# A change to a kernel

A Trainium2 kernel in raw Bass. Each change is traced through the code before it is run; then its result is given, and at the end why.

## The inputs

From the reference program:

~~~python
D_MODEL = 1024
BATCH = 1
SEQ = 1024
DEPTH = 2
GRID_W = 64
CTX_LEN = 256
N_MIXERS = 2
D_INNER = D_MODEL
HEAD_DIM = 64
N_HEADS = D_INNER // HEAD_DIM
N_FGROUPS = 8
FGROUP_DIM = D_INNER // N_FGROUPS
LORA_DECAY = 64
LORA_ICLR = 64
LORA_VRES = 32
N_DIR = 2
N_TSHIFT = 6
N_FOURIER = (DEPTH + 1) // 2
N_RWKV = DEPTH // 2
RMS_EPS = 1e-6
GN_EPS = 64e-5
kernel_name = "fnet_rwkv7_sandwich_adaln_prefix_trunk"
_drawn_inputs = setup_inputs
def setup_inputs(seed: int = 0) -> dict:
    key = jax.random.key(seed)
    ks = iter(jax.random.split(key, 40))
    nrm = lambda shape, s: jax.random.normal(next(ks), shape, jnp.float32) * s
    nv = max(N_RWKV - 1, 0)
    return {
        "x": nrm((BATCH, SEQ, D_MODEL), 1.0),
        "c": nrm((BATCH, D_MODEL), 1.0),
        "ctx": nrm((BATCH, CTX_LEN, D_MODEL), 1.0),
        "c_ctx": nrm((D_MODEL,), 1.0),
        "mod_w": nrm((DEPTH, D_MODEL, 3 * D_MODEL), D_MODEL ** -0.5),
        "mod_b": nrm((DEPTH, 3 * D_MODEL), 0.02),
        "norm_pre": 1.0 + nrm((DEPTH, D_MODEL), 0.05),
        "norm_post": 1.0 + nrm((DEPTH, D_MODEL), 0.05),
        "f_w_in": nrm((N_FOURIER, D_MODEL, 2 * D_INNER), D_MODEL ** -0.5),
        "f_w_mix": nrm((N_FOURIER, N_FGROUPS, FGROUP_DIM, FGROUP_DIM), FGROUP_DIM ** -0.5),
        "f_b_mix": nrm((N_FOURIER, D_INNER), 0.02),
        "f_w_out": nrm((N_FOURIER, D_INNER, D_MODEL), D_INNER ** -0.5),
        "r_mu": jax.random.uniform(next(ks), (N_RWKV, N_TSHIFT, D_MODEL), jnp.float32),
        "r_w_in": nrm((N_RWKV, 4, D_MODEL, D_INNER), D_MODEL ** -0.5),
        "r_w0": jax.random.uniform(next(ks), (N_RWKV, N_DIR, D_INNER), jnp.float32, minval=-3.0, maxval=0.5),
        "r_w1": nrm((N_RWKV, N_DIR, D_MODEL, LORA_DECAY), D_MODEL ** -0.5),
        "r_w2": nrm((N_RWKV, N_DIR, LORA_DECAY, D_INNER), 0.5 * LORA_DECAY ** -0.5),
        "r_a0": nrm((N_RWKV, N_DIR, D_INNER), 0.5),
        "r_a1": nrm((N_RWKV, N_DIR, D_MODEL, LORA_ICLR), D_MODEL ** -0.5),
        "r_a2": nrm((N_RWKV, N_DIR, LORA_ICLR, D_INNER), LORA_ICLR ** -0.5),
        "r_v0": nrm((nv, D_INNER), 0.5),
        "r_v1": nrm((nv, D_MODEL, LORA_VRES), D_MODEL ** -0.5),
        "r_v2": nrm((nv, LORA_VRES, D_INNER), LORA_VRES ** -0.5),
        "r_k_k": 1.0 + nrm((N_RWKV, D_INNER), 0.1),
        "r_k_a": 1.0 + nrm((N_RWKV, D_INNER), 0.1),
        "r_r_k": nrm((N_RWKV, N_HEADS, HEAD_DIM), 0.1),
        "r_ln_w": 1.0 + nrm((N_RWKV, D_INNER), 0.05),
        "r_ln_b": nrm((N_RWKV, D_INNER), 0.01),
        "r_w_out": nrm((N_RWKV, D_INNER, D_MODEL), D_INNER ** -0.5),
    }
def setup_inputs(seed=0):
    import zlib
    import numpy as np
    out = dict(_drawn_inputs(seed))
    spreads = {}
    factors = {'f_b_mix': 3.676, 'r_ln_w': 2.852, 'r_ln_b': 40.768}
    for name, (base, spread) in spreads.items():
        noise = np.random.default_rng([zlib.crc32(name.encode()), seed]).standard_normal(out[name].shape)
        drawn = base * np.exp(spread * noise) if base else spread * noise
        out[name] = __import__('jax').numpy.asarray(drawn.astype(out[name].dtype))
    for name, factor in factors.items():
        out[name] = (out[name] * factor).astype(out[name].dtype)
    return out
~~~

## The kernel

This version passes the check below. Parts that the changes do not touch are left out, as marked.

~~~python
from contextlib import ExitStack
import numpy as np
import concourse.bass as bass
from concourse import mybir
F32 = mybir.dt.float32
I32 = mybir.dt.int32
AX = mybir.AxisListType.X
ALU = mybir.AluOpType
ACT = mybir.ActivationFunctionType
P = 128
D = 1024
KT = D // P
CTX = 256
LAT = 1024
T = CTX + LAT
HD = 64
LORA = 64
NDIR = 2
CH = 128
NCH = T // CH
FG = P
HALF = LAT // 2
# ... lines 23 to 33 left out
FEATS = ("kd0", "b0", "sw0", "negkk", "kd1", "b1", "sw1", "r")
# ... lines 35 to 37 left out
def build(nc, A):
    es = ExitStack()
    with es:
        held = []
        def sem(name):
            held.append(nc.alloc_semaphore(name=name))
            return held[-1]
# ... lines 45 to 49 left out
        def dram(name, shape):
            return nc.dram_tensor(name, shape, F32, kind="Internal").ap()
        x1_d = dram("x1_scratch", [LAT // P, P, D])
        ks_d = dram("ksum_scratch", [KT, P, LAT])
        bv_d = dram("bonus_scratch", [KT, P, LAT])
        gz_d = dram("gate_scratch", [KT, P, LAT])
        fe_d = dram("feature_scratch", [KT * NCH, P, NF, CH])
        ve_d = dram("v_feature_scratch", [KT, P, LAT])
        v_d = dram("v_token_scratch", [KT * NCH, P, P])
        y_d = dram("y_scratch", [LAT // P, P, NDIR, D])
        fe_v = fe_d.rearrange("(j c) p f t -> j p f c t", c=NCH)
        v_v = v_d.rearrange("(j c) s e -> j s c e", c=NCH)
        ps = es.enter_context(nc.psum_tensor("ps", [P, 8, 512], F32))
# ... lines 63 to 74 left out
        def vcol(name, i, n=1):
            return vec[:, bass.ds(VEC[name][0] + i, n)]
# ... lines 77 to 98 left out
        xt = l0.enter_context(nc.sbuf_tensor("xt", [P, KT, T], F32))
        fgo = l0.enter_context(nc.sbuf_tensor("fgo", [P, KT, T], F32))
# ... lines 101 to 108 left out
        with ExitStack() as ph:
            def sb(name, shape):
                return ph.enter_context(nc.sbuf_tensor(name, shape, F32))
# ... lines 112 to 151 left out
            with nc.Block() as block:
                @block.sync
                def _(sp):
# ... lines 155 to 185 left out
                def _(g):
# ... lines 187 to 199 left out
                def _(act):
# ... lines 201 to 247 left out
                def _(v):
# ... lines 249 to 282 left out
                    for g in range(KT):
                        lo, hi = ub[:, U0:U0 + HALF], ub[:, U0 + HALF + 1:T + 2][:, ::-1]
# ... lines 285 to 327 left out
                def _(pe):
# ... lines 329 to 408 left out
        h1 = l0.enter_context(nc.sbuf_tensor("h1", [P, KT, T], F32))
        fo = l0.enter_context(nc.sbuf_tensor("k_feats", [P, 3, NDIR, T], F32))
# ... lines 411 to 413 left out
        with ExitStack() as ph:
            def sb(name, shape):
                return ph.enter_context(nc.sbuf_tensor(name, shape, F32))
            slab = [spare[:, s * 3 * D:(s + 1) * 3 * D] for s in range(2)]
            ORDER = [t for t in range(2, NT)] + [0, 1]
# ... lines 419 to 431 left out
            cols = lambda t: slice(t * P, t * P + P)
# ... lines 433 to 435 left out
            with nc.Block() as block:
                @block.sync
                def _(sp):
# ... lines 439 to 447 left out
                def _(pe):
# ... lines 449 to 493 left out
                def _(act):
# ... lines 495 to 528 left out
                def _(g):
                    def add(n):
                        t = ORDER[n]
                        g.wait_ge(o_used, n + 1)
                        if n == 0:
                            g.wait_ge(xk_in, 16)
                        g.tensor_tensor(xk[:, t], t1[n % 2][:], xk[:, t], ALU.add).then_inc(x_ready, 1)
# ... lines 536 to 554 left out
                def _(v):
# ... lines 556 to 610 left out
                                v.scalar_tensor_tensor(wmid[:, k, :], fgo[:, k, 512:1024], vcol("mu", 4 * KT + k), h1[:, k, 512:1024],
                                                       ALU.mult, ALU.add).then_inc(wmixed, 1)
# ... lines 613 to 615 left out
        dl = fgo
        LB = [(CTX, 512), (CTX + 512, 512)]
        with ExitStack() as ph:
            def sb(name, shape):
                return ph.enter_context(nc.sbuf_tensor(name, shape, F32))
            def chunks(t):
                return t.rearrange("p (c t) -> p c t", t=CH)
            w, w2 = sb("w_slab", [P, 2, KT, P]), sb("lora_up", [P, 2, P])
            hidw = sb("lora_hidden_w", [P, T])
            unit = lambda i, n=1: flat_h0[:, i * T:(i + n) * T]
            kn, sq, hida = [unit(0), unit(1)], unit(2), unit(7)
# ... lines 627 to 645 stand in the diff
            TILES = [(3 + t // 4, t % 4 * P) for t in range(NCH)]
            MIX = {"w": 0, "a": 16, "k": 40, "v": 64, "r": 88, "g": 104}
            UPW = KT
            with nc.Block() as block:
                @block.sync
                def _(sp):
                    def load_w(i):
                        sp.dma_start(w[:, i % 2], A["rwin"][i]).then_inc(w_in[i % 2], 16)
                    def load_w2(e):
                        if e >= 2:
                            sp.wait_ge(up_mm, 3 * (e - 1))
                        sp.dma_start(w2[:, e % 2], A["w2a2"][e % KT, :, 1 - e // KT]).then_inc(w2_in[e % 2], 16)
                    def k_store(j):
# ... lines 659 to 662 left out
                        sp.dma_start(ks_d[j], ksum).then_inc(kd_st, 16)
                        sp.wait_ge(kk_steps, j * KK + KK)
                        for d in range(NDIR):
                            for h, f in enumerate((f"b{d}", f"kd{d}")):
                                sp.dma_start(fe_v[j, half(h), FEATS.index(f)], chunks(fo[half(h), 1, d])).then_inc(kk_st, 16)
                        sp.dma_start(fe_v[j, :, FEATS.index("negkk")], chunks(fo[:, 2, 0])).then_inc(kk_st, 16)
                    def v_store(j):
                        sp.wait_ge(v_out, j * 3 + 3)
                        sp.dma_start(ve_d[j], vo[j % 2][:, 0, CTX:T]).then_inc(v_st[j % 2], 16)
                        sp.wait_ge(v_rev, j * 3 + 3)
                        sp.dma_start(v_v[j], chunks(vo[j % 2][:, 1])).then_inc(v_st[j % 2], 16)
                    def sw_store(j):
# ... lines 675 to 692 stand in the diff
                        load_w2(e)
                    sp.wait_ge(hw_mm, 3)
                    load_w(0)
                    sp.wait_ge(ha_mm, 3)
                    load_w(1)
                    for j in range(1, KT):
                        sp.wait_ge(k_mm, j * 3)
                        load_w(j + 1)
                        load_w2(j + 1)
                        k_store(j - 1)
                    for j in range(KT):
                        sp.wait_ge(*((v_mm, j * 3) if j else (k_mm, KT * 3)))
                        load_w(KT + j + 1)
                        if j < KT - 1:
                            load_w2(KT + j + 1)
# ... lines 708 to 743 stand in the diff
                def _(pe):
                    def block_of(i, bank, b, a, n, src, done, mix0=None):
                        for k in range(KT):
                            if mix0 is not None:
                                pe.wait_ge(mixed, mix0 + b * KT + k + 1)
                            mm = pe.matmul(ps[:, bank, 0:n], w[:, i % 2, k, :], src[:, k, a:a + n], start=k == 0, stop=k == KT - 1)
                        mm.then_inc(done, 1)
                    def up(e, b):
                        a, n = BLK[b]
                        if b == 0:
                            pe.wait_ge(w2_in[e % 2], e // 2 * 16 + 16)
                        if e + b:
                            pe.wait_ge(up_out, e * 6 + b * 2)
                        if e == 0:
                            pe.wait_ge(ha_out, b + 1)
                        elif e == UPW:
                            pe.wait_ge(hw_out, 3)
                        for d in range(NDIR):
                            r = slice(d * LORA, (d + 1) * LORA)
                            mm = pe.matmul(ps[:, 6 + d, 0:n], w2[r, e % 2, :], (hida if e < UPW else hidw)[r, a:a + n], start=True, stop=True)
                        mm.then_inc(up_mm, 1)
                    def norm(j):
                        pe.wait_ge(k_out, j * 6 + 6)
                        if j >= 1:
                            pe.wait_ge(kk_steps, (j - 1) * KK + 6)
                        else:
                            pe.wait_ge(ha_out, 3)
                        for b, (a, n) in enumerate(BLK):
                            mm = pe.matmul(ps[:, 3 + b, 0:n], hones[:], sq[:, a:a + n], start=True, stop=True)
                        mm.then_inc(n_mm, 1)
                    def token_major(j):
                        pe.wait_ge(v_out, j * 3 + 3)
                        if j >= 1:
                            pe.wait_ge(v_rev, j * 3)
                        else:
                            pe.wait_ge(kk_steps, (KT - 1) * KK + 6)
# ... lines 780 to 789 stand in the diff
                            mm = pe.matmul(ps[:, 3 + b, :], hones[:], rk[:, b * 512:(b + 1) * 512], start=True, stop=True)
                        mm.then_inc(b_mm, 1)
                    pe.wait_ge(w_in[0], 16)
                    block_of(0, 1, 1, 0, 512, wmid, hw_mm)
                    for i, b in enumerate((2, 0)):
                        block_of(0, b, i, *BLK[b], xt, hw_mm, MIX["w"])
                    pe.wait_ge(w_in[1], 16)
                    for b, (a, n) in enumerate(BLK):
                        block_of(1, 3 + b, b, *((a, n, xt) if b else (0, n, wmid)), ha_mm, MIX["a"])
                    for j in range(KT):
                        pe.wait_ge(w_in[j % 2], j // 2 * 16 + 32)
# ... lines 801 to 809 left out
                    for j in range(KT):
                        i = KT + j
                        pe.wait_ge(w_in[i % 2], i // 2 * 16 + 32)
                        for b, (a, n) in enumerate(BLK):
                            if j:
                                up(UPW + j - 1, b)
                                pe.wait_ge(v_out, (j - 1) * 3 + b + 1)
                            else:
                                pe.wait_ge(k_out, (KT - 1) * 6 + b * 2 + 2)
                            block_of(i, b, b, a, n, xt, v_mm, None if j else MIX["v"])
                            if b == 0 and j:
# ... lines 821 to 854 stand in the diff
                        a, n = BLK[b]
                        m, j = (0, e - UPW) if e >= UPW else (1, e)
                        act.wait_ge(up_mm, e * 3 + b + 1)
                        if b == 0:
                            if m == 1 and j >= 2:
                                act.wait_ge(kk_steps, (j - 1) * KK)
                                act.wait_ge(kd_steps, (j - 2) * KD + 2)
                            elif m == 0 and j < 2:
                                act.wait_ge((kd_st, kk_st)[j], KT * 80)
                            elif m == 0:
                                act.wait_ge(sw_st[j % 2], j // 2 * 32)
                        for d in range(NDIR):
                            act.activation((sw, sa)[m][j % 2][:, d, a:a + n], ps[:, 6 + d, 0:n], ACT.Sigmoid,
                                           bias=vcol(("w0", "a0")[m], d * KT + j)).then_inc(up_out, 1)
# ... lines 869 to 902 left out
                    for j in range(KT):
                        for b, (a, n) in enumerate(BLK):
                            if j:
                                up_sigmoid(UPW + j - 1, b)
                            act.wait_ge(v_mm, j * 3 + b + 1)
                            if b == 0:
                                if j < 2:
                                    act.wait_ge(kk_steps, (KT - 1 + j) * KK)
                                else:
                                    act.wait_ge(v_st[j % 2], j // 2 * 32)
# ... lines 913 to 939 stand in the diff
                        g.wait_ge(k_out, j * 6 + 6)
                        g.wait_ge(am_ready, j * 2 + 2)
                        for d in range(NDIR):
                            g.tensor_tensor(fo[:, 0, d], kn[j % 2], fo[:, 0, d], ALU.mult).then_inc(kd_steps, 1)
                        g.wait_ge(kd_steps, j * KD + 2)
# ... lines 945 to 950 stand in the diff
                        for b, (a, n) in enumerate(blks):
                            if after is not None:
                                v.wait_ge(after, need[b])
                            o = a if out is xt else 0
                            for k in range(KT):
                                v.scalar_tensor_tensor(out[:, k, o:o + n], dl[:, k, a:a + n], vcol("mu", mu_i * KT + k), h1[:, k, a:a + n],
                                                       ALU.mult, ALU.add).then_inc(mixed, 1)
                    def k_tile(j):
# ... lines 959 to 973 left out
                        v.wait_ge(kk_steps, j * KK + 4)
                        for p_, i, o in banks:
                            count(v.scalar_tensor_tensor(o, i, nkk[:, j:j + 1], p_, ALU.mult, ALU.mult))
                        v.wait_ge(up_out, j * 6 + 6)
                        v.wait_ge(kk_steps, j * KK + 6)
                        for d in range(NDIR):
                            count(v.scalar_tensor_tensor(fo[:, 1, d], fo[:, 2, 0], -1.0, sa[j % 2][:, d], ALU.mult, ALU.mult))
                        assert n[0] == KK
                    def v_tile(j):
                        v.wait_ge(t_mm, j + 1)
                        if j >= 2:
# ... lines 985 to 1001 stand in the diff
                    mix_in(5, BLK[2:], hw_mm, (2,))
                    mix_in(1, BLK[:1], hw_mm, (3,))
                    mix_in(1, BLK[1:], ha_mm, (2, 3))
                    for j in range(KT - 2):
                        k_tile(j)
                    mix_in(2, BLK[:1], k_mm, [(KT - 1) * 3 + 1])
                    k_tile(KT - 2)
                    mix_in(2, BLK[1:], k_mm, [(KT - 1) * 3 + b for b in (2, 3)])
                    k_tile(KT - 1)
# ... lines 1011 to 1033 stand in the diff
        wl = fin.enter_context(nc.sbuf_tensor("w_last", [P, KT, D], F32))
        NL, NH = LAT // P, KT * 2
        ORDER = [t for i in range(NL // 2) for t in (NL // 2 - 1 - i, NL // 2 + i)]
        yi, y, bi, gi = ([fin.enter_context(nc.sbuf_tensor(f"{n}{r}", [P] + s, F32)) for r in range(2)] for n, s in (
            ("y_in", [NDIR, D]), ("y", [D]), ("bonus_in", [KT, P]), ("gate_in", [KT, P])))
# ... lines 1039 to 1042 left out
        def load_tile(sp, n, y_in, b_in, g_in):
            tok = slice(ORDER[n] * P, ORDER[n] * P + P)
# ... lines 1045 to 1066 left out
        with ExitStack() as ph:
            def sb(name, shape):
                return ph.enter_context(nc.sbuf_tensor(name, shape, F32))
# ... lines 1070 to 1082 left out
            with nc.Block() as block:
                @block.sync
                def _(sp):
# ... lines 1086 to 1096 left out
                def _(pe):
# ... lines 1098 to 1127 left out
                def _(act):
# ... lines 1129 to 1161 left out
                def _(g):
# ... lines 1163 to 1169 left out
                def _(v):
# ... lines 1171 to 1186 left out
                    def gate(n):
                        r = n % 2
                        for i in two:
                            half = slice(i * 4, i * 4 + 4)
                            v.wait_ge(turned, n * KT + i * 4 + 4)
                            if n >= 2:
                                v.wait_ge(b_in[r], n // 2 * 16)
                            v.tensor_tensor(gl[r][:, half], gl[r][:, half], bi[r][:, half], ALU.add).then_inc(biased, 1)
                            v.wait_ge(biased, n * 2 + i + 1)
                            if n >= 2:
                                v.wait_ge(g_in[r], n // 2 * 16)
                            v.tensor_tensor(gl[r][:, half], gl[r][:, half], gi[r][:, half], ALU.mult).then_inc(gated, 1)
# ... lines 1199 to 1217 left out
LEVELS = (2, 4, 8, 16, 32)
# ... lines 1219 to 1237 left out
def scan(nc, es, sem, ps, A, fe_d, v_d, y_d, w_last, first):
    load_tile, both_ways, head_sums, centre, squares, square_sums, deviation, inverse, by_deviation = first
    ph = es.enter_context(ExitStack())
    def sb(name, shape, dt=F32):
        return ph.enter_context(nc.sbuf_tensor(name, shape, dt))
# ... lines 1243 to 1260 left out
    SP = sb("SP", [P, NDIR, CK])
# ... lines 1262 to 1269 left out
    pa, pb, pr, psa, pst, py = (sem(n) for n in ("pe_first", "pe_second", "pe_r", "pe_sa", "pe_state", "pe_y"))
# ... lines 1271 to 1302 left out
    def pend_turn(c, rows, sub):
        lo, step = (64, 135) if sub == 0 else (130, 3)
        return E1[lng(c)][rows, lo:lo + step + 1:step]
    with nc.Block() as block:
        @block.sync
        def _(sp):
# ... lines 1309 to 1355 left out
        def _(g):
# ... lines 1357 to 1400 left out
        def _(act):
# ... lines 1402 to 1471 left out
        def _(v):
# ... lines 1473 to 1573 left out
        def _(pe):
            pairs = [(d, h) for d in range(NDIR) for h in two]
            def products(j, cc, d):
# ... lines 1577 to 1582 left out
                cols = [slice(h, h + 3) if is_lat(cc) else slice(2 * h, 3 + h, 2 - h) for h in two]
# ... lines 1584 to 1719 left out
def kernel(x, c, ctx, c_ctx, mod_w, mod_b, norm_pre, norm_post, f_w_in, f_w_mix, f_b_mix, f_w_out,
# ... lines 1721 to 1725 left out
    cols = lambda a: n(a).reshape(-1, P).T
# ... lines 1727 to 1745 left out
    low = [(t // (2 * k) == s // (2 * k)) & (s // k % 2 == 1) & (t // k % 2 == 0) for k in LEVELS]
# ... lines 1747 to 1754 left out
    up = lambda w: n(w).reshape(NDIR * LORA, KT, P).transpose(1, 0, 2)
# ... lines 1756 to 1770 left out
    A = {k: nc.dram_tensor(f"in_{k}", a.shape, F32, kind="ExternalInput").ap() for k, a in arrays.items()}
    A["out"] = nc.dram_tensor("out", [LAT // P, P, D], F32, kind="ExternalOutput").ap()
# ... lines 1773 to 1775 left out
~~~

## The check

Each version is built for the chip and then run in the instruction-level simulator with its race detector on. The run must end, and the outputs must be finite and agree with the reference within bounds. A version can fail by a data race, a semaphore race, a deadlock, NaN or inf, wrong values, a read of memory that it has not written, or a refusal by the build. The simulator fills memory that was never written with NaN and refuses most reads of bytes that still belong to an earlier tile.

## Change 1, to the kernel above

~~~diff
--- before.py
+++ after.py
@@ -627,19 +627,43 @@
             sa = [unit(3 + 2 * u, 2).rearrange("p (d t) -> p d t", d=NDIR) for u in range(2)]
             ksum = fo[:, 2, 1, 0:LAT]
             sw, vo = [fo[:, 0], fo[:, 1]], sa
-            ro, ks, vn = [unit(0), unit(1)], unit(2)[:, 0:LAT], [unit(3)[:, 0:LAT], unit(5)[:, 0:LAT]]
             rk, bv = fo[:, 2, 0, 0:LAT], fo[:, 2, 1, 0:LAT]
-            go, gs = [unit(4)[:, 0:LAT], unit(6)[:, 0:LAT]], [fo[:, 0, u, 0:LAT] for u in range(2)]
+            NPAIR = KT // 2
+            quarter = lambda t, lo, b: t[:, lo:lo + 4, CTX + 512 * b:CTX + 512 * b + 512]
+            four = lambda t: t[:, 0:2048].rearrange("p (k t) -> p k t", k=4)
+            flat2 = lambda t: t.rearrange("p d t -> p (d t)")
+            tok_r = [four(unit(0, 2)), four(flat2(fo[:, 0])), quarter(xt, 0, 1), four(unit(3, 2))]
+            tok_g = [quarter(h1, 0, 0), quarter(h1, 0, 1), quarter(h1, 4, 1), quarter(h1, 4, 0)]
+            wsum = lambda i: h1[:, 2 * i:2 * i + 2, 0:CTX]
+            wsum_k = lambda i, k: h1[:, 2 * i + k // 2, k % 2 * P:k % 2 * P + P]
+            low = lambda u, k, n=2: dl[:, 4 * u + k // 2:4 * u + (k + n) // 2, 0:CTX]
+            low_k = lambda u, k: dl[:, 4 * u + k // 2, k % 2 * P:k % 2 * P + P]
+            part = {"p1": unit(0, 2)[:, 2048:2560], "p5": unit(3, 2)[:, 2048:2560], "u2": flat2(fo[:, 0])[:, 2048:2560]}
+            ro = [[unit(7)[:, 0:LAT], unit(2)[:, 0:LAT]], [flat2(fo[:, 1])[:, i * LAT:i * LAT + LAT] for i in range(2)]]
+            kvcol = lambda i: xt[:, 4 * i:4 * i + 4, 0:CTX]
+            four_c = lambda t: t.rearrange("p (k t) -> p k t", k=4)
+            ks, vn = [kvcol(0), four_c(unit(5)[:, 0:LAT])], [kvcol(1), four_c(unit(6)[:, 0:LAT])]
+            go = [[dl[:, u * 4 + i, CTX:CTX + 512] for i in range(4)] for u in range(2)]
+            gs = [flat2(fo[:, 0])[:, i * 512:i * 512 + 512] for i in range(4)]
+            PARTS = lambda q: (1, 5, 6, 3, 7, 2, 4) if q else (1, 2, 5, 6, 3, 7, 4)
+            OUTS = lambda q: ("12", "22", "11", "21") if q else ("11", "12", "22", "21")
+            part_done = lambda q, i: q * 7 + PARTS(q).index(i) + 1
+            sum_done = lambda q, o: q * 3 + OUTS(q).index(o) + 1
+            out_done = lambda q, o: (q - NPAIR) * 4 + OUTS(q).index(o) + 1
+            KEPT = {"p1": 1, "p5": 2, "u2": 3}
+            BX, BY, BZ = (0, 5), (1, 6), (2, 7)
+            RTILE = lambda i: i // 2 + i % 2 * NPAIR
             w_in, w2_in = [sem(f"w_in{u}") for u in range(2)], [sem(f"lora_up_in{u}") for u in range(2)]
             mixed, hw_mm, ha_mm, hw_out, ha_out = (sem(n) for n in ("mixed", "lora_w_mm", "lora_a_mm", "lora_w_out", "lora_a_out"))
             up_mm, up_out, sw_st = sem("up_mm"), sem("up_out"), [sem(f"sw_stored{u}") for u in range(2)]
             k_mm, k_out, n_mm, root, am_ready, kk_steps, kd_steps, kd_st, kk_st = (sem(n) for n in (
                 "k_mm", "k_out", "kk_norm_mm", "kk_root", "k_factor_ready", "kk_steps", "kd_steps", "kd_stored", "kk_stored"))
             v_mm, v_out, t_mm, v_rev, v_st = sem("v_mm"), sem("v_out"), sem("v_turned_mm"), sem("v_turned"), [sem(f"v_stored{u}") for u in range(2)]
-            r_mm, kv_in, r_out, rkc, b_mm, b_out, b_st = (sem(n) for n in (
-                "r_mm", "kv_in", "r_out", "rk_ready", "b_mm", "b_out", "b_stored"))
+            kv_in, r_out, rkc, b_mm, b_out, b_st = [sem(f"kv_in{u}") for u in range(2)], *(sem(n) for n in ("r_out", "rk_ready", "b_mm", "b_out", "b_stored"))
             r_st = [sem(f"r_stored{u}") for u in range(2)]
-            g_mm, g_sig, g_out, g_st = sem("g_mm"), sem("g_sig"), sem("g_out"), [sem(f"g_stored{u}") for u in range(2)]
+            g_sig, g_out, g_st = sem("g_sig"), sem("g_out"), [sem(f"g_stored{u}") for u in range(2)]
+            p_mm, p_kept, p_sum, tok_ready, ws_ready, low_in = (sem("part_mm"), sem("part_kept"), sem("parts_summed"), sem("token_sums"),
+                                                                sem("weight_sums"), [sem(f"low_in{u}") for u in range(2)])
             KK, KD = 8, 3
             pair = lambda t: t.rearrange("p (b t) -> p b t", b=2)
             half = lambda h: slice(h * HD, (h + 1) * HD)
@@ -675,18 +699,28 @@
                         sp.wait_ge(up_out, (UPW + j) * 6 + 6)
                         for d in range(NDIR):
                             sp.dma_start(fe_v[j, :, FEATS.index(f"sw{d}")], chunks(sw[j % 2][:, d])).then_inc(sw_st[j % 2], 16)
-                    def load_kv(j):
-                        sp.dma_start(ks, ks_d[j]).then_inc(kv_in, 16)
-                        sp.dma_start(vn[j % 2], ve_d[j]).then_inc(kv_in, 16)
-                    def r_store(j):
-                        sp.wait_ge(r_out, j * 2 + 2)
-                        sp.dma_start(fe_v[j, :, FEATS.index("r"), 2:NCH], chunks(ro[j % 2][:, CTX:T])).then_inc(r_st[j % 2], 16)
-                    def b_store(j):
-                        sp.wait_ge(b_out, j + 1)
-                        sp.dma_start(bv_d[j], bv).then_inc(b_st, 16)
-                    def g_store(j):
-                        sp.wait_ge(g_out, j * 2 + 2)
-                        sp.dma_start(gz_d[j], go[j % 2]).then_inc(g_st[j % 2], 16)
+                    def load_kv(i):
+                        if i >= 2:
+                            sp.wait_ge(rkc, i - 1)
+                            sp.wait_ge(b_out, i - 1)
+                        sp.dma_start(ks[i % 2], four_c(ks_d[RTILE(i)])).then_inc(kv_in[i % 2], 16)
+                        sp.dma_start(vn[i % 2], four_c(ve_d[RTILE(i)])).then_inc(kv_in[i % 2], 16)
+                    def r_store(q):
+                        sp.wait_ge(p_sum, q * 3 + 3)
+                        sp.wait_ge(r_out, q + 1)
+                        for i in range(2):
+                            sp.dma_start(fe_v[q + NPAIR * i, :, FEATS.index("r"), 2:NCH], chunks(ro[q % 2][i])).then_inc(r_st[q % 2], 16)
+                    def b_store(i):
+                        sp.wait_ge(b_out, i + 1)
+                        sp.dma_start(bv_d[RTILE(i)], bv).then_inc(b_st, 16)
+                    def g_store(q, o):
+                        sp.wait_ge(g_out, out_done(q, o))
+                        b = int(o[1]) - 1
+                        sp.dma_start(gz_d[q % NPAIR + NPAIR * (int(o[0]) - 1), :, b * 512:b * 512 + 512], go[q % 2][OUTS(q).index(o)]).then_inc(g_st[q % 2], 16)
+                    def load_low(q):
+                        sp.dma_start(low(q % 2, 0, KT), A["rwin"][2 * KT + q // NPAIR * KT + NPAIR + q % NPAIR].rearrange("p (a b) e -> p a (b e)", b=2)).then_inc(low_in[q % 2], 16)
+                    def load_top(q):
+                        load_w(2 * KT + q // NPAIR * KT + q % NPAIR)
                     sp.dma_start(w[:, 0], A["w1"]).then_inc(w_in[0], 16)
                     sp.dma_start(w[:, 1], A["a1"]).then_inc(w_in[1], 16)
                     for e in range(2):
@@ -708,36 +742,41 @@
                         if j == 0:
                             k_store(KT - 1)
                         else:
+                            if j == 1:
+                                sp.wait_ge(mixed, MIX["r"])
+                                load_low(0)
+                                load_low(1)
                             v_store(j - 1)
                             sw_store(j - 1)
-                    for j in range(KT):
-                        sp.wait_ge(*((r_mm, j * 2) if j else (v_mm, KT * 3)))
-                        load_w(2 * KT + j + 1)
-                        if j == 0:
-                            v_store(KT - 1)
-                            sw_store(KT - 1)
-                            sp.wait_ge(kd_st, KT * 80)
-                            sp.wait_ge(kk_st, KT * 80)
-                            for u in range(2):
-                                sp.wait_ge(v_st[u], KT // 2 * 32)
+                    sp.wait_ge(v_mm, KT * 3)
+                    load_top(1)
+                    sp.wait_ge(kd_st, KT * 80)
+                    sp.wait_ge(kk_st, KT * 80)
+                    sp.wait_ge(v_st[0], KT // 2 * 32)
+                    load_kv(0)
+                    sw_store(KT - 1)
+                    v_store(KT - 1)
+                    sp.wait_ge(v_st[1], KT // 2 * 32)
+                    load_kv(1)
+                    for q in range(2 * NPAIR):
+                        if 1 <= q <= NPAIR:
+                            for i in range(2):
+                                b_store(2 * q - 2 + i)
+                                if q < NPAIR:
+                                    load_kv(2 * q + i)
+                        if q < NPAIR:
+                            r_store(q)
                         else:
-                            sp.wait_ge(rkc, j)
-                            if j >= 2:
-                                sp.wait_ge(b_out, j - 1)
-                        load_kv(j)
-                        if j >= 1:
-                            b_store(j - 1)
-                        r_store(j)
-                    for j in range(KT):
-                        sp.wait_ge(*((g_mm, j * 2) if j else (r_mm, KT * 2)))
-                        if j < KT - 1:
-                            load_w(3 * KT + j + 1)
-                        if j == 0:
-                            b_store(KT - 1)
-                        g_store(j)
+                            for o in OUTS(q):
+                                g_store(q, o)
+                        if q + 2 < 2 * NPAIR:
+                            sp.wait_ge(p_mm, q * 7 + 7)
+                            sp.wait_ge(ws_ready, q * 4 + 4)
+                            load_top(q + 2)
+                            load_low(q + 2)
                     for u in range(2):
-                        sp.wait_ge(r_st[u], KT // 2 * 16)
-                        sp.wait_ge(g_st[u], KT // 2 * 16)
+                        sp.wait_ge(r_st[u], NPAIR // 2 * 32)
+                        sp.wait_ge(g_st[u], NPAIR // 2 * 64)
                         sp.wait_ge(sw_st[u], KT // 2 * 32)
                     sp.wait_ge(b_st, KT * 16)
                 @block.tensor
@@ -780,10 +819,10 @@
                         for t, (bank, a) in enumerate(TILES):
                             mm = pe.transpose(ps[:, bank, a:a + P], vo[j % 2][:, 0, t * P:t * P + P], ident[:])
                         mm.then_inc(t_mm, 1)
-                    def bonus(j):
-                        pe.wait_ge(rkc, j + 1)
-                        if j >= 1:
-                            pe.wait_ge(b_out, j)
+                    def bonus(i):
+                        pe.wait_ge(rkc, i + 1)
+                        if i >= 1:
+                            pe.wait_ge(b_out, i)
                         else:
                             pe.wait_ge(v_rev, KT * 3)
                         for b in range(2):
@@ -821,34 +860,49 @@
                                 token_major(j - 1)
                             if b == 1 and j == 0:
                                 norm(KT - 1)
-                    for j in range(KT):
-                        i = 2 * KT + j
-                        pe.wait_ge(w_in[i % 2], i // 2 * 16 + 32)
-                        for b, (a, n) in enumerate(LB):
-                            if j:
-                                pe.wait_ge(r_out, (j - 1) * 2 + b + 1)
+                    def product(q, i):
+                        u = q % 2
+                        bank = {1: BX, 6: BX, 7: BX, 4: BX, 5: BY, 3: BY, 2: BZ}[i][u]
+                        tok = tok_g if q >= NPAIR else tok_r
+                        x = {1: quarter(xt, 0, 0), 2: quarter(xt, 4, 0), 3: quarter(xt, 4, 1), 4: tok[3], 5: tok[0], 6: tok[1], 7: tok[2]}[i]
+                        weights = lambda k: {1: w[:, u, k, :], 2: w[:, u, 4 + k, :], 4: low_k(u, 4 + k)}[i] if i in (1, 2, 4) else wsum_k({5: 0, 6: 1, 7: 2, 3: 3}[i], k)
+                        if i == 1:
+                            pe.wait_ge(w_in[u], 160 + q // 2 * 16)
+                            if q == 0:
+                                pe.wait_ge(v_out, KT * 3 - 2)
+                            elif q == 1:
+                                pe.wait_ge(v_rev, KT * 3)
+                                pe.wait_ge(up_out, 12 * KT)
                             else:
-                                up(UPW + KT - 1, b)
-                                pe.wait_ge(v_out, (KT - 1) * 3 + b + 1)
-                            block_of(i, b, b, a, n, xt, r_mm, None if j else MIX["r"])
-                            if b == 0:
-                                if j:
-                                    bonus(j - 1)
-                                else:
-                                    token_major(KT - 1)
-                        if j == 0:
-                            up(UPW + KT - 1, 2)
-                    for j in range(KT):
-                        i = 3 * KT + j
-                        pe.wait_ge(w_in[i % 2], i // 2 * 16 + 32)
-                        for b, (a, n) in enumerate(LB):
-                            if j:
-                                pe.wait_ge(g_out, (j - 1) * 2 + b + 1)
-                            else:
-                                pe.wait_ge(r_out, (KT - 1) * 2 + b + 1)
-                            block_of(i, b, b, a, n, xt, g_mm, None if j else MIX["g"])
-                            if j == 0 and b == 0:
-                                bonus(KT - 1)
+                                pe.wait_ge(p_sum, q * 3 - 3)
+                                pe.wait_ge(*((r_out, q - 1) if q < NPAIR + 2 else (g_out, out_done(q - 2, "21"))))
+                        if q == 0 and i == 2:
+                            pe.wait_ge(v_out, KT * 3)
+                        if i in (5, 6, 7, 3):
+                            pe.wait_ge(ws_ready, q * 4 + {5: 1, 6: 2, 7: 3, 3: 4}[i])
+                        if q % NPAIR == 0 and i in (5, 6, 7, 4):
+                            pe.wait_ge(tok_ready, q + {5: 1, 6: 2, 7: 3, 4: 4}[i])
+                        if q == NPAIR and i in (1, 3, 2):
+                            pe.wait_ge(mixed, MIX["g"] + {1: 4, 3: 8, 2: 16}[i])
+                        if i in (6, 3, 7):
+                            pe.wait_ge(p_kept, q * 3 + KEPT[{6: "p1", 3: "p5", 7: "u2"}[i]])
+                        if i == 4:
+                            pe.wait_ge(low_in[u], q // 2 * 16 + 16)
+                            pe.wait_ge(p_sum, sum_done(q, "22"))
+                        for k in range(4):
+                            if q == 0 and i in (1, 2):
+                                pe.wait_ge(mixed, MIX["r"] + 4 * (i - 1) + k + 1)
+                            mm = pe.matmul(ps[:, bank, :], weights(k), x[:, k, :], start=k == 0 and i in (1, 5, 2), stop=k == 3, skip_group_check=True)
+                        mm.then_inc(p_mm, 1)
+                    for q in range(2 * NPAIR):
+                        for i in PARTS(q):
+                            if q == 0 and i == 4:
+                                token_major(KT - 1)
+                            product(q, i)
+                            if q == 0 and i in (1, 2, 5):
+                                up(UPW + KT - 1, (1, 2, 5).index(i))
+                            if 1 <= q <= NPAIR and i in (6, 7):
+                                bonus(2 * q - 2 + (6, 7).index(i))
                 @block.scalar
                 def _(act):
                     def up_sigmoid(e, b):
@@ -913,27 +967,50 @@
                             act.activation(vo[j % 2][:, 0, a:a + n], ps[:, b, 0:n], ACT.Copy).then_inc(v_out, 1)
                             if j == 0 and b == 1:
                                 norm_root(KT - 1)
-                    for j in range(KT):
-                        for b, (a, n) in enumerate(LB):
-                            if j == 0:
-                                up_sigmoid(UPW + KT - 1, b)
-                            act.wait_ge(r_mm, j * 2 + b + 1)
-                            if b == 0 and j >= 2:
-                                act.wait_ge(r_st[j % 2], j // 2 * 16)
-                                act.wait_ge(rkc, j - 1)
-                            if b == 0 and j < 2:
-                                act.wait_ge(kd_steps, KT * KD)
-                            act.activation(ro[j % 2][:, a:a + n], ps[:, b, 0:n], ACT.Copy).then_inc(r_out, 1)
-                        if j == 0:
-                            up_sigmoid(UPW + KT - 1, 2)
-                    for u in range(2):
-                        act.wait_ge(sw_st[u], KT // 2 * 32)
-                    for j in range(KT):
-                        for b in range(2):
-                            act.wait_ge(g_mm, j * 2 + b + 1)
-                            if b == 0 and j >= 2:
-                                act.wait_ge(g_out, (j - 1) * 2)
-                            act.activation(gs[j % 2][:, b * 512:(b + 1) * 512], ps[:, b, :], ACT.Sigmoid).then_inc(g_sig, 1)
+                    def keep(q, name):
+                        act.wait_ge(p_mm, part_done(q, {"p1": 1, "p5": 5, "u2": 6}[name]))
+                        if q:
+                            act.wait_ge(p_sum, q * 3)
+                        elif name == "p1":
+                            act.wait_ge(kk_steps, KT * KK)
+                            act.wait_ge(kd_steps, KT * KD)
+                        elif name == "p5":
+                            act.wait_ge(v_st[0], KT // 2 * 32)
+                        else:
+                            act.wait_ge(sw_st[0], KT // 2 * 32)
+                        act.activation(part[name], ps[:, (BY if name == "p5" else BX)[q % 2], :], ACT.Copy).then_inc(p_kept, 1)
+                    def r_copy(q):
+                        act.wait_ge(p_mm, part_done(q, 4))
+                        if q == 0:
+                            act.wait_ge(kk_steps, KT * KK)
+                        elif q == 1:
+                            act.wait_ge(sw_st[1], KT // 2 * 32)
+                        else:
+                            act.wait_ge(r_st[q % 2], q // 2 * 32)
+                            act.wait_ge(rkc, 2 * q - 2)
+                        act.activation(ro[q % 2][1][:, 0:512], ps[:, BX[q % 2], :], ACT.Copy).then_inc(r_out, 1)
+                    def g_sigmoid(q, o):
+                        i, p = OUTS(q).index(o), q - NPAIR
+                        if o == "21":
+                            act.wait_ge(p_mm, part_done(q, 4))
+                        else:
+                            act.wait_ge(p_sum, sum_done(q, o))
+                        if p:
+                            act.wait_ge(g_out, p * 4 - 3 + i)
+                        act.activation(gs[i], ps[:, BX[q % 2], :] if o == "21" else go[q % 2][i], ACT.Sigmoid).then_inc(g_sig, 1)
+                    for q in range(2 * NPAIR):
+                        for i, name in enumerate(("p1", "p5", "u2")):
+                            keep(q, name)
+                            if q == 0:
+                                up_sigmoid(UPW + KT - 1, i)
+                        if q < NPAIR:
+                            r_copy(q)
+                        else:
+                            if q == NPAIR:
+                                for u in range(2):
+                                    act.wait_ge(sw_st[u], KT // 2 * 32)
+                            for o in OUTS(q):
+                                g_sigmoid(q, o)
                 @block.gpsimd
                 def _(g):
                     for j in range(KT):
@@ -945,6 +1022,21 @@
                         if j:
                             g.wait_ge(kd_st, j * 80)
                         g.tensor_tensor(ksum, fo[:, 0, 0, CTX:T], fo[:, 0, 1, CTX:T], ALU.add).then_inc(kd_steps, 1)
+                    pairs = lambda t: t.rearrange("p (a b) e -> p a (b e)", b=2)
+                    g.wait_ge(mixed, MIX["r"])
+                    for q in range(2 * NPAIR):
+                        u = q % 2
+                        a11, a12, a21, a22 = (pairs(w[:, u, 0:4]), pairs(w[:, u, 4:8]), low(u, 0, 4), low(u, 4, 4))
+                        if q:
+                            g.wait_ge(p_mm, part_done(q - 1, 7))
+                        g.wait_ge(low_in[u], q // 2 * 16 + 16)
+                        g.tensor_tensor(wsum(0), a21, a22, ALU.add).then_inc(ws_ready, 1)
+                        g.wait_ge(w_in[u], 160 + q // 2 * 16)
+                        g.wait_ge(ws_ready, q * 4 + 1)
+                        g.tensor_tensor(wsum(1), wsum(0), a11, ALU.subtract).then_inc(ws_ready, 1)
+                        g.tensor_tensor(wsum(2), a11, a21, ALU.subtract).then_inc(ws_ready, 1)
+                        g.wait_ge(ws_ready, q * 4 + 2)
+                        g.tensor_tensor(wsum(3), a12, wsum(1), ALU.subtract).then_inc(ws_ready, 1)
                 @block.vector
                 def _(v):
                     def mix_in(mu_i, blks, after=None, need=None, out=xt):
@@ -985,17 +1077,50 @@
                             v.wait_ge(v_st[j % 2], j // 2 * 32)
                         for b, (a, n) in enumerate(BLK):
                             v.tensor_copy(vo[j % 2][:, 1, a:a + n], ps[:, 3 + b, 0:n]).then_inc(v_rev, 1)
-                    def rk_tile(j):
-                        v.wait_ge(r_out, j * 2 + 2)
-                        v.wait_ge(kv_in, j * 32 + 32)
-                        if j:
-                            v.wait_ge(b_mm, j)
-                        v.scalar_tensor_tensor(rk, ro[j % 2][:, CTX:T], vcol("r_k", j), ks, ALU.mult, ALU.mult).then_inc(rkc, 1)
-                    def bonus_out(j):
-                        v.wait_ge(b_mm, j + 1)
-                        if j:
-                            v.wait_ge(b_st, j * 16)
-                        v.tensor_tensor(pair(bv), ps[:, 3:5, :], pair(vn[j % 2]), ALU.mult).then_inc(b_out, 1)
+                    def rk_tile(i):
+                        q, m = divmod(i, 2)
+                        if m:
+                            v.wait_ge(r_out, q + 1)
+                        v.wait_ge(p_sum, q * 3 + 3)
+                        v.wait_ge(kv_in[i % 2], i // 2 * 32 + 32)
+                        if i:
+                            v.wait_ge(b_mm, i)
+                        v.scalar_tensor_tensor(four_c(rk), four_c(ro[q % 2][m]), vcol("r_k", RTILE(i)), ks[i % 2], ALU.mult, ALU.mult).then_inc(rkc, 1)
+                    def bonus_out(i):
+                        v.wait_ge(b_mm, i + 1)
+                        if i:
+                            v.wait_ge(b_st, i * 16)
+                        v.tensor_tensor(four_c(bv), ps[:, 3:5, :].rearrange("p b (k t) -> p (b k) t", k=2), vn[i % 2], ALU.mult).then_inc(b_out, 1)
+                    def add(q, o):
+                        u = q % 2
+                        last, bank, name = {"11": (2, BZ, "p1"), "12": (3, BY, "u2"), "22": (7, BX, "p5")}[o]
+                        if o == OUTS(q)[0]:
+                            if q == 1:
+                                v.wait_ge(sw_st[1], KT // 2 * 32)
+                            elif 2 <= q < NPAIR:
+                                v.wait_ge(r_st[u], q // 2 * 32)
+                            elif q >= NPAIR + 2:
+                                v.wait_ge(g_st[u], (q - NPAIR) // 2 * 64)
+                        v.wait_ge(p_mm, part_done(q, last))
+                        v.wait_ge(p_kept, q * 3 + KEPT[name])
+                        i, b = int(o[0]) - 1, int(o[1]) - 1
+                        out = ro[u][i][:, b * 512:b * 512 + 512] if q < NPAIR else go[u][OUTS(q).index(o)]
+                        v.tensor_tensor(out, ps[:, bank[u], :], part[name], ALU.add).then_inc(p_sum, 1)
+                    def gate(q, o):
+                        i = OUTS(q).index(o)
+                        v.wait_ge(g_sig, (q - NPAIR) * 4 + i + 1)
+                        c = go[q % 2][i]
+                        v.tensor_tensor(c, gs[i], ps[:, BX[q % 2], :] if o == "21" else c, ALU.mult).then_inc(g_out, 1)
+                    def mix_gate(lo, b, i):
+                        v.wait_ge(p_mm, part_done(NPAIR - 1, i))
+                        cols = slice(CTX + 512 * b, CTX + 512 * b + 512)
+                        for k in range(lo, lo + 4):
+                            v.scalar_tensor_tensor(xt[:, k, cols], dl[:, k, cols], vcol("mu", 3 * KT + k), h1[:, k, cols], ALU.mult, ALU.add).then_inc(mixed, 1)
+                    def token_sum(out, a, b, have):
+                        if have:
+                            v.wait_ge(tok_ready, have)
+                        v.tensor_tensor(out, a, b, ALU.subtract).then_inc(tok_ready, 1)
+                    x11, x12, x21, x22 = quarter(xt, 0, 0), quarter(xt, 0, 1), quarter(xt, 4, 0), quarter(xt, 4, 1)
                     mix_in(4, (BLK[2], BLK[0]))
                     mix_in(5, BLK[:1], hw_mm, (1,), wmid)
                     mix_in(5, BLK[1:2])
@@ -1011,23 +1136,55 @@
                     for j in range(KT - 1):
                         v_tile(j)
                     mix_in(0, LB, v_mm, [(KT - 1) * 3 + b for b in (2, 3)])
-                    v_tile(KT - 1)
+                    v.wait_ge(mixed, MIX["g"])
+                    v.wait_ge(kk_steps, KT * KK)
+                    v.wait_ge(kd_steps, KT * KD)
+                    token_sum(tok_r[0], x12, x11, 0)
+                    v.wait_ge(sw_st[0], KT // 2 * 32)
+                    token_sum(tok_r[1], x22, tok_r[0], 1)
+                    token_sum(tok_r[2], x22, x12, 1)
+                    v.wait_ge(v_st[0], KT // 2 * 32)
+                    token_sum(tok_r[3], x21, tok_r[1], 2)
                     v.wait_ge(kk_st, KT * 80)
                     v.wait_ge(kd_st, KT * 80)
-                    for j in range(KT - 1):
-                        rk_tile(j)
-                        bonus_out(j)
-                    mix_in(3, LB, r_mm, [(KT - 1) * 2 + b for b in (1, 2)])
-                    rk_tile(KT - 1)
-                    bonus_out(KT - 1)
-                    for u in range(2):
-                        v.wait_ge(v_st[u], KT // 2 * 32)
-                    for j in range(KT):
-                        for b in range(2):
-                            v.wait_ge(g_sig, j * 2 + b + 1)
-                            if b == 0 and j >= 2:
-                                v.wait_ge(g_st[j % 2], j // 2 * 16)
-                            v.tensor_tensor(go[j % 2][:, b * 512:(b + 1) * 512], gs[j % 2][:, b * 512:(b + 1) * 512], ps[:, b, :], ALU.mult).then_inc(g_out, 1)
+                    for q in range(NPAIR):
+                        first_, second_, third_, _ = OUTS(q)
+                        if q:
+                            rk_tile(2 * q - 1)
+                            bonus_out(2 * q - 2)
+                            bonus_out(2 * q - 1)
+                        if q == NPAIR - 1:
+                            mix_gate(0, 0, 1)
+                        add(q, first_)
+                        if q == NPAIR - 1:
+                            mix_gate(4, 1, 3)
+                        add(q, second_)
+                        if q == NPAIR - 1:
+                            mix_gate(0, 1, 7)
+                            v.wait_ge(mixed, MIX["g"] + 12)
+                            token_sum(tok_g[0], x12, x11, 4)
+                        add(q, third_)
+                        if q == 0:
+                            v_tile(KT - 1)
+                        if q == NPAIR - 1:
+                            token_sum(tok_g[1], x22, tok_g[0], 5)
+                            mix_gate(4, 0, 2)
+                            v.wait_ge(mixed, MIX["g"] + 16)
+                            token_sum(tok_g[2], x22, x12, 6)
+                            token_sum(tok_g[3], x21, tok_g[1], 6)
+                        rk_tile(2 * q)
+                    for q in range(NPAIR, 2 * NPAIR):
+                        first_, second_, third_, fourth_ = OUTS(q)
+                        if q == NPAIR:
+                            rk_tile(2 * q - 1)
+                            bonus_out(2 * q - 2)
+                            bonus_out(2 * q - 1)
+                        add(q, first_)
+                        add(q, second_)
+                        gate(q, first_)
+                        add(q, third_)
+                        for o in (second_, third_, fourth_):
+                            gate(q, o)
         l0.close()
         free_semaphores()
         fin = es.enter_context(ExitStack())
~~~

### Trace

1. Inventory by hunk.
- Setup: new views over `unit(...)`, `fo`, context columns of `xt`, `h1`, `dl`; bank triples BX/BY/BZ = 0,1,2 for even q and 5,6,7 for odd q; new semaphores.
- SP: `load_kv`, `r_store`, `b_store`, `g_store`, `load_low`, `load_top`, new tail loop.
- PE: `product`, seven per q, eight q; `bonus` on banks 3,4.
- ACT: `keep`, `r_copy`, `g_sigmoid`.
- GpSimd: four weight sums per q into `h1` context columns.
- Vector: token sums, `add`, `gate`, `mix_gate`, moved `v_tile(KT - 1)`.

2. Algebra. S1=a21+a22, S2=S1-a11, S3=a11-a21, S4=a12-S2; T1=x12-x11, T2=x22-T1, T3=x22-x12, and `tok[3]` = x21-T2, which is -T4. The weights map {5:S1, 6:S2, 7:S3, 3:S4}. BX gathers P1, P1+P6, +P7, then +P4 with the sign already turned. "11" = BZ(P2)+p1; "12" = BY(P5+P3)+u2; "22" = BX(U3)+p5; "21" = BX. These are the Winograd identities. Output half i is `w` (top) or `low` (bottom), input half is k 0..3 or 4..7, so the blocks agree.

3. PSUM accumulation. `start=k == 0 and i in (1, 5, 2)` begins BX, BY, BZ over all 512 columns; 6, 7, 4 and 3 go without start and add where bits are set, as the Trainium skill says of `has_written`. No other start lands in the same bank between: `bonus` uses 3 and 4, `up` uses 6 and 7. Does `up(15, b)` in q=0 meet q=1's banks? q=1 waits `up_out` 12*KT = 96, the last value. `token_major(7)` fills 3,4,5; q=1 waits `v_rev` 24 before bank 5.

4. Mid-group reads. p1 is read by ACT after `part_done(q,1)`; product 6 waits `p_kept` 3q+1. p5: product 3 waits 3q+2. u2: product 7 waits 3q+3. "22" reads BX after 7; product 4 waits `sum_done(q,"22")`: q=0 gives 3, q=1 gives 5. Bank reuse two q later: q=2 waits p_sum 3 and r_out 1; q=5 waits p_sum 12 and r_out 4; q=6 waits p_sum 15 and g_out 4, the "21" gate of q=4. Every reader is covered, so no bank collision here.

5. Weights. Slot totals: 16 for w1/a1 plus eight k/v loads = 144. The old loop's last call, j=7, is `load_w(16)`, which is top(0), giving w_in[0]=160. `load_top(1)` follows v_mm 24 and gives w_in[1]=160. q=4 needs 192: tops 0, 2, 4 give 144+48. `low_in` q//2*16+16 likewise. Overwrite of slot u waits `p_mm` 7q+7 and `ws_ready` 4q+4, covering both PE and GpSimd readers.

6. Weight sums share one buffer. GpSimd waits `part_done(q-1,7)`; in both orders 5, 6, 3 precede 7. S2 waits for S1, S4 waits count 4q+2, S2's increment; S3 is behind S2 on each core. Are `h1`/`dl` context columns free? `mixed` 88 counts 16+24+24+24, through the v mix; the r and g mixes touch only latent columns. SP waits the same 88 before `load_low`.

7. Token sums, r. T1 in `unit(0, 2)` follows kk_steps 64 and kd_steps 24, T2 in `fo[:, 0]` follows sw_st[0] 128, and -T4 in `unit(3, 2)` follows v_st[0] 128. T3 overwrites x12 in place after tok_ready 1, when T1's read is done; no product uses raw x12. Parts sit at 2048:2560, beyond the 2048 columns used by sums. SP issues `v_store(6)` and `sw_store(6)` in v's last trip, so these waits can be met before any q=0 product.

8. Token sums, g. In q=3 x11 is rewritten after product 1 (p_mm 22), x22 after 3 (25), T3's place after 7 (26), x21 after 2 (27). `tok_g[0]` lands on h1(0,0) after `mixed` 104+12, so that quarter's mix has read it; (4,0) is overwritten only after +16. tok_ready runs 5..8 and PE at q=4 waits 4+1..4+4; raw quarters wait +4, +8, +16, matching mix order 11, 22, 12, 21.

9. Output buffers. `ro[0]` uses unit(7) and unit(2): hida's readers precede p_mm on PE, sq's users precede kk_steps 64. `ro[1]` in fo[:,1] waits sw_st[1] 128. q=2 rewrites after r_st[0] 32, two stores, and r_copy(2) after rkc 2, i.e. rk_tile(1). `go` is first written after `mixed` 120, when no mix needs dl; q=6 waits g_st 64, four stores. `gs` covers tok_r[1], last read in q=3; ACT's wait on p_sum 13 follows q=4 products in PE order.

10. Bonus inputs. load_kv(0) into xt context follows v_mm 24; load_kv(1) into units 5, 6 follows v_st[1] 128. For i=6, rkc 5 and b_out 5 mean tile 4's readers are done. kv_in per slot: i=7 waits 128, from loads 1, 3, 5, 7. Only one load per slot is outstanding, so no foreign increment meets the wait. The ve_d/ks_d reads follow the full kd_st count and the full count of the v_st slot that stored their tile.

11. Deadlock, q=0. PE: 1, up0, 2, up1, 5, up2, 6, 3, 7, token_major(7), 4. up1 needs up_out 92, from ACT after keep p1. up2 needs 94, after keep p5, whose product 5 precedes up2. Vector's three adds precede v_tile(7), and product 7 precedes token_major, which needs only v_rev 21. SP's sw_store(7) and v_store(7) follow load_kv(0), which rk_tile(0) needs. This trip drains.

12. Deadlock, q=1 and q=4. PE: after 6, bonus(0) needs rkc 1 from vector's q=0. rk_tile(1) needs b_mm 1, kv_in[1] 32; bonus(1) after 7 needs rkc 2 and b_out 1; bonus_out(1) needs b_st 16 from b_store(0), first in SP's q=1. SP's q=0 tail needs only p_mm 7. At q=4, bonus_out(7) needs b_st 112, given by b_store(6), issued after r_store(3) and load_top(5), both fed by q=3. gate(4,first) needs g_sig 1; ACT reaches it after three keeps, none needing a gate. g_sigmoid for p≥1 waits 4p-3+i, exactly the previous reader of gs[i].

13. Operands. `four_c` and `quarter` give equal [P,4,256] and [P,4,512] shapes; bank 3:5 merges as 512-step b and 256-step k. GpSimd touches only SBUF. All partitions start at 0. Final waits: r_st 64, g_st 128, b_st 128 equal the totals. Whether `skip_group_check` is an accepted keyword is not printed elsewhere; it stays a small doubt. Left-out lines defining `flat_h0` and `wmid` hide whether they overlap.

14. Weighing. No wait lacks its increment, and no overwrite is open. The riskiest access is the in-place and late rewriting of xt and h1 quarters around q=3 and q=4, closed by `v.wait_ge(p_mm, part_done(NPAIR - 1, i))` and `v.wait_ge(mixed, MIX["g"] + 16)`. One Winograd level in fp32 should cost little accuracy. The forecast is that the version passes.

Verdict before the run: it passes the check (chance of passing: 83 in 100).

### Result

The version passed the check. It also gave the right result on a Trainium2 chip.

## Why change 1 passed

A near version failed with a semaphore race:

~~~text
SemaphoreRace: DVE (I-4936) waits for semaphore $128 kv_in >= 96, which can be met by SP (I-2614) (incremented it to 80), SP (I-2615) (incremented it to 96) and also by SP (I-2620) (incremented it to 112), SP (I-2621) (incremented it to 128): on hardware the wait may pass after either.
~~~

From that version to this one:

~~~diff
--- before.py
+++ after.py
@@ -660,5 +660,5 @@
                 "k_mm", "k_out", "kk_norm_mm", "kk_root", "k_factor_ready", "kk_steps", "kd_steps", "kd_stored", "kk_stored"))
             v_mm, v_out, t_mm, v_rev, v_st = sem("v_mm"), sem("v_out"), sem("v_turned_mm"), sem("v_turned"), [sem(f"v_stored{u}") for u in range(2)]
-            kv_in, r_out, rkc, b_mm, b_out, b_st = (sem(n) for n in ("kv_in", "r_out", "rk_ready", "b_mm", "b_out", "b_stored"))
+            kv_in, r_out, rkc, b_mm, b_out, b_st = [sem(f"kv_in{u}") for u in range(2)], *(sem(n) for n in ("r_out", "rk_ready", "b_mm", "b_out", "b_stored"))
             r_st = [sem(f"r_stored{u}") for u in range(2)]
             g_sig, g_out, g_st = sem("g_sig"), sem("g_out"), [sem(f"g_stored{u}") for u in range(2)]
@@ -704,6 +704,6 @@
                             sp.wait_ge(rkc, i - 1)
                             sp.wait_ge(b_out, i - 1)
-                        sp.dma_start(ks[i % 2], four_c(ks_d[RTILE(i)])).then_inc(kv_in, 16)
-                        sp.dma_start(vn[i % 2], four_c(ve_d[RTILE(i)])).then_inc(kv_in, 16)
+                        sp.dma_start(ks[i % 2], four_c(ks_d[RTILE(i)])).then_inc(kv_in[i % 2], 16)
+                        sp.dma_start(vn[i % 2], four_c(ve_d[RTILE(i)])).then_inc(kv_in[i % 2], 16)
                     def r_store(q):
                         sp.wait_ge(p_sum, q * 3 + 3)
@@ -1083,5 +1083,5 @@
                             v.wait_ge(r_out, q + 1)
                         v.wait_ge(p_sum, q * 3 + 3)
-                        v.wait_ge(kv_in, i * 32 + 32)
+                        v.wait_ge(kv_in[i % 2], i // 2 * 32 + 32)
                         if i:
                             v.wait_ge(b_mm, i)
~~~

The place where the near version broke is the load of the bonus inputs. In the near version every load raised one `kv_in`. The message shows the wait for 96, which is `rk_tile(2)`: loads of tile 2 bring 80 and 96, and those of tile 3 bring 112 and 128. Tile 3 waits only for `rkc` 2 and `b_out` 2. Vector gives both before `rk_tile(2)`, so both tiles can be in flight, and tile 3's increments can stand in for missing ones of tile 2.

Here `kv_in[i % 2]` counts one slot, with `i // 2 * 32 + 32`. Tile 2 waits for 64 on slot 0. Slot 0's next raiser is tile 4, which SP holds at `sp.wait_ge(rkc, i - 1)`, that is `rkc` 3, and `rk_tile(2)` itself gives that after its wait. So only tile 2's two loads can meet the wait.

The deciding rule stands in the message, and the Trainium skill's page on DMA bandwidth and descriptors agrees: one semaphore per in-flight slot, not one per stream. The chip gave the right result for this version; no run of the near version on a chip is shown.

The trace in hindsight. The forecast was right. Step 10 decided it: "Only one load per slot is outstanding, so no foreign increment meets the wait" is the near version's fault, closed; 128 for tile 7 recounts as four slot-1 loads of 32.

Two steps overstate. Step 11, token_major "needs only v_rev 21": it also waits `v_out` 24. Step 12, "SP's q=0 tail needs only p_mm 7": it also waits `ws_ready` 4. Both extra waits are met, so the deadlock reasoning stands.

Step 14 named the `xt` and `h1` rewriting as riskiest; the shown failure was on `kv_in`. The result settles step 13's doubts: `skip_group_check` is accepted, and no clash of `flat_h0` with `wmid`, whose lines are left out, showed.

To carry over. When a change lets loads into two alternating buffers be in flight together, check that each increment a wait does not count is ordered after that wait or after the increments it counts, as it is here, where each slot has its own semaphore and the slot's next load is held until after that wait.
